# A change to a kernel

A Trainium2 kernel in raw Bass. Each change is traced through the code before it is run; then its result is given, and at the end why.

## The inputs

From the reference program:

~~~python
D_MODEL = 1024
BATCH = 1
SEQ = 256
DEPTH = 1
EPS = 1e-6
GDN_HEADS = 4
GDN_DK = 128
GDN_DV = 128
CONV_K = 4
CHUNK = 64
SWA_HEADS = 8
SWA_DH = 64
DILATED_BRANCHES = ((128, 1), (512, 4), (2048, 16))
SWA_BLOCK = 128
REL_BUCKETS = 32
REL_MAX_DIST = 2048
N_EXPERTS = 32
TOP_K = 4
D_FF = D_MODEL
SWIGLU_LIMIT = 7.0
SWIGLU_ALPHA = 1.702
MOE_BLOCK = 256
IN_WIDTHS = (GDN_HEADS * GDN_DK, GDN_HEADS * GDN_DK, GDN_HEADS * GDN_DV, GDN_HEADS * GDN_DV,
             GDN_HEADS, GDN_HEADS, SWA_HEADS * SWA_DH, SWA_HEADS * SWA_DH, SWA_HEADS * SWA_DH)
IN_DIM = sum(IN_WIDTHS)
CONV_DIM = 2 * GDN_HEADS * GDN_DK + GDN_HEADS * GDN_DV
MIX_WIDTH = GDN_HEADS * GDN_DV + SWA_HEADS * SWA_DH
kernel_name = 'hymba_gdn_dilated_swa_moe'
_drawn_inputs = setup_inputs
def setup_inputs(seed: int = 0) -> dict:
    key = jax.random.key(seed)
    ks = jax.random.split(key, 18)
    f32 = jnp.float32
    L = DEPTH
    nrm = jax.random.normal
    dt = jnp.exp(jax.random.uniform(ks[5], (L, GDN_HEADS), f32, math.log(1e-3), math.log(1e-1)))
    return {
        'x': nrm(ks[0], (BATCH, SEQ, D_MODEL), f32),
        'norm1_w': 1.0 + 0.05 * nrm(ks[1], (L, D_MODEL), f32),
        'w_in': nrm(ks[2], (L, D_MODEL, IN_DIM), f32) * D_MODEL ** -0.5,
        'conv_w': nrm(ks[3], (L, CONV_K, CONV_DIM), f32) * CONV_K ** -0.5,
        'a_log': jnp.log(jax.random.uniform(ks[4], (L, GDN_HEADS), f32, 1.0, 16.0)),
        'dt_bias': dt + jnp.log(-jnp.expm1(-dt)),
        'gdn_norm_w': 1.0 + 0.05 * nrm(ks[6], (L, GDN_DV), f32),
        'q_norm_w': 1.0 + 0.05 * nrm(ks[7], (L, SWA_DH), f32),
        'k_norm_w': 1.0 + 0.05 * nrm(ks[8], (L, SWA_DH), f32),
        'rel_bias': 0.5 * nrm(ks[9], (REL_BUCKETS, SWA_HEADS), f32),
        'w_out': nrm(ks[10], (L, MIX_WIDTH, D_MODEL), f32) * MIX_WIDTH ** -0.5,
        'norm2_w': 1.0 + 0.05 * nrm(ks[11], (L, D_MODEL), f32),
        'w_router': nrm(ks[12], (L, D_MODEL, N_EXPERTS), f32) * D_MODEL ** -0.5,
        'b_router': 0.01 * nrm(ks[13], (L, N_EXPERTS), f32),
        'w_gate_up': nrm(ks[14], (L, N_EXPERTS, D_MODEL, 2 * D_FF), f32) * D_MODEL ** -0.5,
        'b_gate_up': 0.01 * nrm(ks[15], (L, N_EXPERTS, 2 * D_FF), f32),
        'w_down': nrm(ks[16], (L, N_EXPERTS, D_FF, D_MODEL), f32) * D_FF ** -0.5,
        'b_down': 0.01 * nrm(ks[17], (L, N_EXPERTS, D_MODEL), f32),
    }
def setup_inputs(seed=0):
    import zlib
    import numpy as np
    out = dict(_drawn_inputs(seed))
    spreads = {}
    factors = {'k_norm_w': 4.171, 'b_gate_up': 8.0, 'b_down': 8.0}
    for name, (base, spread) in spreads.items():
        noise = np.random.default_rng([zlib.crc32(name.encode()), seed]).standard_normal(out[name].shape)
        drawn = base * np.exp(spread * noise) if base else spread * noise
        out[name] = __import__('jax').numpy.asarray(drawn.astype(out[name].dtype))
    for name, factor in factors.items():
        out[name] = (out[name] * factor).astype(out[name].dtype)
    return out
~~~

## The kernel

This version passes the check below. Parts that the changes do not touch are left out, as marked.

~~~python
import math
from contextlib import ExitStack
import concourse.bass as bass
import numpy as np
from concourse import mybir
ALU = mybir.AluOpType
ACT = mybir.ActivationFunctionType
AX_X = mybir.AxisListType.X
F32 = mybir.dt.float32
I32 = mybir.dt.int32
U32 = mybir.dt.uint32
P = 128
EPS = 1e-6
HG, DK = 4, 128
HS, DH = 8, 64
CONV_K = 4
BRANCHES = ((128, 1), (512, 4), (2048, 16))
REL_BUCKETS, REL_MAX_DIST = 32, 2048
N_EXP, TOP_K = 32, 4
LIMIT, ALPHA = 7.0, 1.702
# ... lines 21 to 26 stand in the diff
    near = REL_BUCKETS // 2
    n = np.maximum(dist, 0)
    far = near + (np.log(np.maximum(n, 1) / near) / math.log(REL_MAX_DIST / near)
# ... lines 30 to 63 left out
def evacuated(user):
    return (RING + list(LATE_UNITS)).index(user) + 1
def z_bank(user):
    return LATE_UNITS[user] if user in LATE_UNITS else 5 + RING.index(user) % 3
class Tally:
    def __init__(self, eng, sem):
        self.eng, self.sem, self.n = eng, sem, 0
    def mark(self, ins):
        ins.then_inc(self.sem, 1)
        self.n += 1
    def step(self, ins):
        self.mark(ins)
        self.eng.wait_ge(self.sem, self.n)
def hybrid_layer(nc, x, norm1_w, w_in, conv_w, a_log, dt_bias, gdn_norm_w, q_norm_w, k_norm_w,
                 rel_bias, w_out, norm2_w, w_router, b_router, w_gate_up, b_gate_up, w_down,
                 b_down, dist_table, out):
    S, D = x.shape[1], x.shape[2]
    T = S // P
    KT = D // P
    C_GDN = 3 * HG * DK
    C_GATE, C_BA = C_GDN, C_GDN + HG * DK
# ... lines 85 to 89 left out
    with ExitStack() as ctx:
        def sb(name, shape, dt=F32):
            return ctx.enter_context(nc.sbuf_tensor(name, shape, dt))
        def sem(name):
            return ctx.enter_context(nc.semaphore(name))
        SLOT = 2048
        ZPAD, ZSWA, MATS = 12 * (S + 4), 3 * T * 512, 6 * 512
        store = sb("store", [P, 4 * SLOT + ZPAD + ZSWA + MATS + 10 * SLOT])
        REST = 4 * SLOT + ZPAD + ZSWA + MATS
        END = REST + 8 * SLOT
        assert ZPAD + ZSWA + MATS >= 4 * SLOT + 3 * S
        hx = sb("hx", [P, T, D])
        arena1 = sb("arena1", [P, T, D])
        arena2 = store[:, END:END + KT * S].rearrange("p (k s) -> p k s", k=KT)
        nw = store[:, END + SLOT:END + SLOT + D]
        zswa = store[:, 4 * SLOT + ZPAD:4 * SLOT + ZPAD + ZSWA].rearrange("p (u n) -> p u n", n=512)
        qkT = sb("qkT", [P, 2, HS // 2, S])
        zpad = store[:, 4 * SLOT:4 * SLOT + ZPAD].rearrange("p (c s) -> p c s", c=12)
        conv = sb("conv", [P, 12, S])
        gate = sb("gate", [P, T, HG * DK])
        bias = sb("bias", [P, HS, S])
        sc = sb("sc", [P, 2, 512])
        pt = store[:, END + SLOT + D:END + 2 * SLOT].rearrange("p (g n) -> p g n", g=2)
        mats = store[:, REST - MATS:REST].rearrange("p (m n) -> p m n", n=512)
        ident = sb("ident", [P, P])
# ... lines 115 to 130 stand in the diff
        cw = sb("cw", [P, CONV_K, 12])
        nrm = sb("nrm", [P, 8, 32])
        rel = sb("rel", [REL_BUCKETS + 1, HS])
        parity = sb("parity", [1, MAXB], I32)
# ... lines 135 to 140 stand in the diff
        zpm = store[:, 4 * SLOT:4 * SLOT + 6 * 512].rearrange("p (m n) -> p m n", n=512)
        MAT = [dict(N=mats[:, 3 * t + 0], L=mats[:, 3 * t + 1], A=mats[:, 3 * t + 2],
                    D=zpm[:, 3 * t + 0], E=zpm[:, 3 * t + 1], F=zpm[:, 3 * t + 2],
                    G=a1m[:, 2 * t], H=a1m[:, 2 * t + 1], I=zswa[:, t], V=zswa[:, 2 + t])
# ... lines 145 to 157 left out
        SGT = qk[:, 1, 0:S]
        SEL = qk[:, 1, S:S + T * SLOTS].rearrange("p (t s) -> p t s", t=T)
        oh_cur = qk[:, 1, S + T * SLOTS:S + T * SLOTS + SLOTS]
        SG = qk[:, 2, 0:T * 2 * SLOTS].rearrange("p (t s) -> p t s", t=T)
# ... lines 162 to 177 left out
        bank = [ctx.enter_context(nc.psum_tensor(f"bank{i}", [P, 512], F32)) for i in range(8)]
        swa_s = [bank[5], bank[6]]
        fd_dram = nc.dram_tensor("bias_by_distance", [HS, P, TW], F32, kind="Internal").ap()
        ld_x = [sem(f"ld_x{t}") for t in range(T)]
        ld_nw, ld_ba, ld_small, ld_rel = (sem(n) for n in ("ld_nw", "ld_ba", "ld_small", "ld_rel"))
        ld_win = [sem(f"ld_win{i}") for i in range(4)]
        ld_wout, ld_nw2, ld_wr, ld_moe = sem("ld_wout"), sem("ld_nw2"), sem("ld_wr"), sem("ld_moe")
        ld_tile = [sem(f"ld_tile{i}") for i in range(6)]
        st_dist, ld_bias, st_out = sem("st_dist"), sem("ld_bias"), sem("st_out")
        consts, rel_one = sem("consts"), sem("rel_one")
# ... lines 188 to 197 stand in the diff
        l2_sq, l2_psum, l2_root, l2_done = sem("l2_sq"), sem("l2_psum"), sem("l2_root"), sem("l2_done")
        gdn_psum, gdn_dve, gdn_act = sem("gdn_psum"), sem("gdn_dve"), sem("gdn_act")
        s_psum, s_max, p_exp, p_ready, pt_psum, pt_ready, o_psum, o_ready = (
            sem(n) for n in ("s_psum", "s_max", "p_exp", "p_ready", "pt_psum", "pt_ready", "o_psum", "o_ready"))
        h_psum, h_ready, h_sq, hn_ready, hT_psum, hnT_ready = (
            sem(n) for n in ("h_psum", "h_ready", "h_sq", "hn_ready", "hT_psum", "hnT_ready"))
        lg_psum, lg_max, lg_exp, mask_ready, gates_ready, gT_psum, gT_ready = (
            sem(n) for n in ("lg_psum", "lg_max", "lg_exp", "mask_ready", "gates_ready", "gT_psum", "gT_ready"))
        cnt_psum, nb_ready, end_psum, rm_ready, rt_psum, rt_ready, tab_psum, tab_ready = (
            sem(n) for n in ("cnt_psum", "nb_ready", "end_psum", "rm_ready", "rt_psum", "rt_ready", "tab_psum",
                             "tab_ready"))
        w_used = sem("w_used")
        wgu_used, wdn_used = sem("wgu_used"), sem("wdn_used")
        g_min, sig_ready, act_ready, actT_psum, actT_ready = (
            sem(n) for n in ("g_min", "sig_ready", "act_ready", "actT_psum", "actT_ready"))
        S_ready, SG_ready, oh_ready, SGT_psum, SGT_ready = (
            sem(n) for n in ("S_ready", "SG_ready", "oh_ready", "SGT_psum", "SGT_ready"))
        zeroed, xg_psum, xg_ready, xgT_psum, xgT_ready, y_ready, acc_done, out_ready = (
            sem(n) for n in ("zeroed", "xg_psum", "xg_ready", "xgT_psum", "xgT_ready", "y_ready", "acc_done",
                             "out_ready"))
        block = ctx.enter_context(nc.Block())
        win = w_in[0].rearrange("(k p) n -> p k n", p=P)
# ... lines 220 to 225 stand in the diff
            if slot < 6:
                return REST + (slot - 4) * SLOT + odd * 8 * SLOT
            return REST + (slot - 4) * SLOT
# ... lines 229 to 231 left out
        def heads(ap, h=HG):
            return ap.rearrange("p (h n) -> p h n", h=h)
        def wide(cols, n):
            return cols.unsqueeze(2).to_broadcast([cols.shape[0], cols.shape[1], n])
        def each_head(mask):
            return mask.unsqueeze(1).to_broadcast([P, HG, P])
        def expert_tile(e_ap, tile):
            if tile < 4:
                half, m = divmod(tile, 2)
                src = w_gate_up[0][e_ap, half * 4 * P:(half + 1) * 4 * P, :]
                return src.rearrange("a (p m i) n -> p m (a i n)", p=P, m=2)[:, m]
            half = tile - 4
            src = w_down[0][e_ap, half * 4 * P:(half + 1) * 4 * P, :]
            return src.rearrange("a (p c) n -> p (a c n)", p=P)
        def tile_dst(tile, odd=0):
            return store[:, bass.ds(slot_at(2 * tile, odd), 2 * SLOT)]
        @block.sync
# ... lines 249 to 255 stand in the diff
                if j >= 4:
                    sp.wait_ge(z_psum, 2 * (j - 4) + 3)
                sp.dma_start(piece(j), win[:, :, c0:c0 + 512]).then_inc(ld_win[j % 4], 16)
                if j == 3:
                    sp.wait_ge(dist_ready, 1)
                    sp.dma_start(fd_dram, fdist.unsqueeze(1).to_broadcast([HS, P, TW])).then_inc(st_dist, 16)
# ... lines 262 to 266 left out
            for i in (3, 0, 1, 2):
                sp.wait_ge(z_psum, 2 * (3 if i == 3 else 4 + i) + 3)
# ... lines 269 to 279 left out
            sp.dma_start(tile_dst(1, 1), expert_tile(slice(1, 2), 1)).then_inc(ld_tile[1], 16)
            sp.wait_ge(gdn_dve, DVE_DONE[1, "N"])
            sp.dma_start(bdn, b_down[0]).then_inc(ld_moe, 16)
            sp.wait_ge(w_used, 1)
            sp.dma_start(tile_dst(5), expert_tile(slice(0, 1), 5)).then_inc(ld_tile[5], 16)
            sp.wait_ge(h_psum, 2 * T)
            sp.dma_start(tile_dst(4), expert_tile(slice(0, 1), 4)).then_inc(ld_tile[4], 16)
            sp.dma_start(tile_dst(0, 1), expert_tile(slice(1, 2), 0)).then_inc(ld_tile[0], 16)
            sp.wait_ge(hn_ready, 2 * T)
# ... lines 289 to 295 stand in the diff
            def load_sets(m, lag):
                e = expert_of(m + (2 - lag))
                odd = sp.value_load(parity[0:1, bass.ds(m + (2 - lag), 1)], min_val=0, max_val=1)
# ... lines 299 to 319 left out
            for i in range(2 * T):
                t, c = i // 2, slice((i % 2) * 512, (i % 2 + 1) * 512)
                sp.wait_ge(out_ready, i + 1)
                sp.dma_start(out[0, t * P:(t + 1) * P, c], hx[:, t, c]).then_inc(st_out, 16)
            sp.wait_ge(st_out, 16 * 2 * T)
# ... lines 325 to 333 stand in the diff
                             allow_small_or_imprecise_dtypes=True))
            c.mark(pool.iota(iota_b[:], [[1, MAXB]], base=0, channel_multiplier=0,
# ... lines 336 to 381 stand in the diff
            pool.wait_ge(s_psum, 6)
            pool.memset(yb, 0.0).then_inc(zeroed, 1)
# ... lines 384 to 397 stand in the diff
            for i in range(2 * T):
                t, q = divmod(i, 2)
                act.wait_ge(xT_psum, i + 1)
                xt.mark(act.copy(xnT[:, 4 * q:4 * q + 4, t * P:(t + 1) * P], heads(bank[i][:])))
# ... lines 402 to 409 left out
            for dst, src in small:
                act.dma_start(dst, src).then_inc(ld_small, 16)
            z = Tally(act, z_evac)
            def evac(u):
# ... lines 414 to 422 stand in the diff
                    z.mark(act.copy(zswa[:, u - 7], src[:]))
                else:
                    z.mark(act.copy(gate[:, u - 13], src[:]))
            def flip(u):
                a, t = divmod(u, T)
                act.wait_ge(qkT_psum, u + 1)
                act.wait_ge(dec_dve, 2)
                z.mark(act.activation(qkT[:, a, :, t * P:(t + 1) * P],
                                      heads(bank[z_bank(f"f{u}")][:]), ACT.Copy,
                                      scale=col[:, 17 + a:18 + a]))
            si = Tally(act, silu_ready)
            def silu(u):
# ... lines 435 to 476 stand in the diff
            gs, hs, ht, le = (Tally(act, q) for q in (gsilu, h_sq, hnT_ready, lg_exp))
            for kind, a, s in ORDER:
                if kind == "z":
                    evac(a)
                elif kind == "s":
                    act.wait_ge(z_evac, evacuated(14))
                    gs.mark(act.activation(gate[:], gate[:], ACT.Silu))
                elif kind == "n":
                    act.wait_ge(swa_ss, 4)
                    Tally(act, swa_root).mark(act.activation(nrm[:, 3], nrm[:, 2], ACT.Sqrt,
                                                                 bias=col[:, 0:1], scale=1.0 / DH))
                elif kind == "f":
                    flip(a)
                elif kind == "gdn":
                    m, X = MAT[a], bank[2 * a]
# ... lines 492 to 498 left out
                    elif s in ACT_STAGES:
                        act.wait_ge(gdn_psum, PE_DONE[a, s])
                        dst = {3: "E", 4: "N", 5: "E", 7: "N", 8: "E", 9: "N"}[s]
                        gdn.mark(act.copy(m[dst], X[:]))
                elif kind == "S":
# ... lines 504 to 506 left out
                    for h in range(n):
                        w = 512 // n
                        pe_.mark(act.activation(sc[:, g % 2, h * w:(h + 1) * w], sc[:, g % 2, h * w:(h + 1) * w],
                                                ACT.Exp, bias=nrm[:, 4, 8 * (g % 2) + h:8 * (g % 2) + h + 1],
                                                accum_out=nrm[:, 4, 16 + 8 * (g % 2) + h:17 + 8 * (g % 2) + h]))
# ... lines 512 to 516 left out
                elif kind == "A":
                    act.wait_ge(h_ready, 2 * a + 2)
                    st.step(act.activation(hn[:, a, :], hx[:, a, :], ACT.Square, accum_out=nrm[:, 0, a:a + 1]))
                    hs.mark(act.activation(nrm[:, 1, a:a + 1], nrm[:, 0, a:a + 1], ACT.Sqrt, bias=col[:, 0:1],
                                           scale=1.0 / D))
# ... lines 522 to 525 left out
                elif kind == "G":
                    act.wait_ge(lg_max, a + 1)
                    le.mark(act.activation(ex[a], top[a][:, 0:TOP_K], ACT.Exp, bias=nrm[:, 7, a:a + 1],
                                           accum_out=nrm[:, 7, 2 + a:3 + a]))
# ... lines 530 to 535 left out
            xr, yr, sr, gr2 = Tally(act, xg_ready), Tally(act, y_ready), Tally(act, sig_ready), Tally(act, SGT_ready)
# ... lines 537 to 541 left out
            with act.Fori(0, n_blocks) as b:
                act.wait_ge(g_min, b + 1)
                act.activation(sg, gt, ACT.Sigmoid, scale=ALPHA).then_inc(sig_ready, 1)
                act.wait_ge(SGT_psum, b + 1)
                act.copy(SGT, bank[7][:, 0:S]).then_inc(SGT_ready, 1)
                act.wait_ge(xg_psum, b + 2)
                act.copy(xg, bank[6][:]).then_inc(xg_ready, 1)
                act.wait_ge(wdn_used, 2 * b + 2)
                act.copy(yb, bank[7][:]).then_inc(y_ready, 1)
        @block.vector
        def _(dve):
# ... lines 553 to 607 stand in the diff
                    st.mark(dve.tensor_scalar(conv[:, c, :], zpad[:, c, 0:S], cw[:, 0, c:c + 1], None, ALU.mult))
                for i in range(1, CONV_K):
                    for c in pair:
                        dve.wait_ge(dve_step, st.n - 1)
                        ins = dve.scalar_tensor_tensor(out=conv[:, c, :], in0=zpad[:, c, i:i + S],
                                                       scalar=cw[:, i, c:c + 1], in1=conv[:, c, :],
                                                       op0=ALU.mult, op1=ALU.add)
                        if c == pair[1] and i == CONV_K - 1:
# ... lines 616 to 621 stand in the diff
                v = conv[:, c0:c0 + 2, :].rearrange("p c s -> p (c s)")
                l2.mark(dve.tensor_tensor(v, v, a1m[:, u], ALU.mult))
            dve.wait_ge(dec_act, 5)
            st.step(dve.tensor_tensor(gd[:, 10], gd[:, 2], gd[:, 7], ALU.mult))
# ... lines 626 to 630 left out
            for kind, a, s in ORDER:
# ... lines 632 to 685 left out
                if kind == "gdn":
                    t, m = a, MAT[a]
                    X, Y, Z = bank[2 * t], bank[2 * t + 1], bank[4]
# ... lines 689 to 697 stand in the diff
                        st.step(dve.tensor_tensor(heads(m["G"]), heads(m["D"]), each_head(ident[:]), ALU.add))
                        gdn.mark(dve.tensor_tensor(heads(m["H"]), heads(Z[:]), wide(gd[:, 2, t], P), ALU.mult))
# ... lines 700 to 711 left out
                        st.step(dve.tensor_tensor(heads(m["I"]), heads(Y[:]), wide(gd[:, 10, t], P), ALU.mult))
# ... lines 713 to 720 left out
                            st.mark(dve.tensor_tensor(heads(m["I"]), heads(Y[:]), wide(gd[:, 8, t], P), ALU.mult))
# ... lines 722 to 747 left out
                if kind == "S":
# ... lines 749 to 761 left out
                    c0 = 8 * (g % 2)
                    st.step(dve.reduce_max(nrm[:, 4, c0:c0 + n], heads(sc[:, g % 2], n), AX_X))
                    sm.mark(dve.tensor_scalar(nrm[:, 4, c0:c0 + n], nrm[:, 4, c0:c0 + n], -1.0, None, ALU.mult))
                elif kind == "T":
                    n_exp += n
                    c0 = 16 + 8 * (g % 2)
# ... lines 768 to 819 left out
            with dve.Fori(0, n_blocks) as b:
# ... lines 821 to 841 left out
                dve.tensor_tensor(gt.rearrange("q (c r) -> q r c", c=4), up.rearrange("q (r c) -> q r c", c=4),
                                  sg.rearrange("q (r c) -> q r c", c=4), ALU.mult).then_inc(act_ready, 1)
# ... lines 844 to 847 left out
            for i in range(2 * T):
                t, hf = divmod(i, 2)
                dve.wait_ge(acc_done, i + 1)
                v = hx[:, t, hf * 512:(hf + 1) * 512]
                dve.tensor_tensor(v, bank[i][:], v, ALU.add).then_inc(out_ready, 1)
# ... lines 853 to 867 stand in the diff
                if i >= 3:
                    pe.wait_ge(z_evac, i - 2)
                return bank[z_bank(user)]
            def take_shared(step):
                for users, first in ((BANK4, None), (BANK7, ("z", "f2", None))):
# ... lines 873 to 876 left out
                    if kind == "z":
                        pe.wait_ge(z_evac, evacuated(a))
                    elif kind == "gdn":
# ... lines 880 to 887 stand in the diff
                    dst = bank[z_bank(u)]
                else:
# ... lines 890 to 899 stand in the diff
                pe.wait_ge(ld_win[j % 4], 16 * (j // 4 + 1))
                w = piece(j)
                if j >= 3:
                    for k in ks:
# ... lines 904 to 923 stand in the diff
            for t in range(T):
                mm(bank[4][:, 4 * t:4 * t + 4], ucum[:], gd[:, 9, t], start=True, stop=True)
                ins = mm(bank[4][:, 8 + 4 * t:12 + 4 * t], ones[:], gd[:, 9, t], start=True, stop=True)
            Tally(pe, gc_psum).mark(ins)
            unit(3)
            gr = Tally(pe, gcrow_psum)
            for t in range(T):
                pe.wait_ge(ug_ready, HG * (t + 1))
# ... lines 932 to 947 stand in the diff
            kT = lambda t, h: conv[:, HG + h, t * P:(t + 1) * P]
            qT = lambda t, h: conv[:, h, t * P:(t + 1) * P]
            vT = lambda t, h: conv[:, 2 * HG + h, t * P:(t + 1) * P]
            hp = Tally(pe, h_psum)
            def project(i, ks):
                t, hf = divmod(i, 2)
                for k in ks:
                    lhsT = mix_gdn[:, k] if k < HG else mix_swa[:, k - HG]
                    last = mm(bank[H_BANK[i]][:], lhsT[:, t * P:(t + 1) * P],
# ... lines 957 to 968 left out
            for kind, a, s in ORDER:
# ... lines 970 to 991 left out
                if kind == "f":
                    pe.wait_ge(swa_normed, a + 1)
                    dst = ring_bank(f"f{a}")
# ... lines 995 to 1031 left out
                if kind == "gdn":
                    t, m = a, MAT[a]
                    X, Y, Z = bank[2 * t], bank[2 * t + 1], bank[4]
# ... lines 1035 to 1264 left out
~~~

## The check

Each version is built for the chip and then run in the instruction-level simulator with its race detector on. The run must end, and the outputs must be finite and agree with the reference within bounds. A version can fail by a data race, a semaphore race, a deadlock, NaN or inf, wrong values, a read of memory that it has not written, or a refusal by the build. The simulator fills memory that was never written with NaN and refuses most reads of bytes that still belong to an earlier tile.

## Change 1, to the kernel above

~~~diff
--- before.py
+++ after.py
@@ -21,6 +21,7 @@
 EARLY_BLOCKS = 8
 SLOTS = 64
 MASKED = -1e30
+FAR = 1e30
 ABSENT = 1024.0
 def distance_table(seq):
     dist = seq - 1 - np.arange(seq + P)
@@ -115,16 +116,14 @@
         ones = sb("ones", [P, P])
         ucum = sb("ucum", [P, P])
         ustr = sb("ustr", [P, P])
-        m_in = sb("m_in", [P, P])
-        m_out = sb("m_out", [P, P])
+        m_in, m_out, m_tri = (gate[:, 1, P * i:P * (i + 1)] for i in range(3))
         slot2 = sb("slot2", [P, 2, SLOTS])
         rep4 = sb("rep4", [N_EXP, P])
         iota_e = sb("iota_e", [P, N_EXP])
         iota_b = sb("iota_b", [N_EXP, MAXB])
         col = sb("col", [P, 64])
-        ba = sb("ba", [P, T, 2 * HG])
         gd = sb("gd", [P, 12, T, HG])
-        wba = sb("wba", [P, KT, 2 * HG])
+        wba = gate[:, 0, S:S + KT * N_EXP].rearrange("p (k n) -> p k n", k=KT)
         brt = sb("brt", [P, N_EXP])
         own = sb("own", [N_EXP, MAXB])
         oh4 = sb("oh4", [P, MAXB])
@@ -135,6 +134,9 @@
         nbl = sb("nbl", [1, 64], I32)
         xn, hn = arena1, arena1
         xnT, hnT = arena2, arena2
+        diag = [sc[:, t, 0:P] for t in range(T)]
+        junk = bias[:].rearrange("p h s -> p (h s)").rearrange("p (t d) -> p t d", t=T)
+        baT, fold = gate[:, 0, 0:S], nrm[:, 7, 16:16 + 2 * HG]
         mix_gdn, mix_swa = arena2[:, 0:HG], conv[:, 2 * HG:3 * HG]
         ug = arena1[:, 0, :].rearrange("p (t n) -> p t n", t=T)
         a1m = arena1[:].rearrange("p t d -> p (t d)").rearrange("p (m n) -> p m n", n=512)
@@ -188,10 +190,11 @@
         dve_step, act_step, pool_step = sem("dve_step"), sem("act_step"), sem("pool_step")
         x_sq, xn_ready, xT_psum, xnT_ready = sem("x_sq"), sem("xn_ready"), sem("xT_psum"), sem("xnT_ready")
         dist_psum, dist_ready, cw_ready = (sem(n) for n in ("dist_psum", "dist_ready", "cw_ready"))
-        z_psum, z_evac = sem("z_psum"), sem("z_evac")
+        z_psum, z_evac, ba_psum = sem("z_psum"), sem("z_evac"), sem("ba_psum")
+        ba_fold = sem("ba_fold")
         dec_dve, dec_act, g_ready, ug_ready = sem("dec_dve"), sem("dec_act"), sem("g_ready"), sem("ug_ready")
-        gc_psum, gcrow_psum, gap_ready, e_ready, emask_ready = (
-            sem(n) for n in ("gc_psum", "gcrow_psum", "gap_ready", "e_ready", "emask_ready"))
+        gc_psum, gcrow_psum, gap_ready, e_ready = (
+            sem(n) for n in ("gc_psum", "gcrow_psum", "gap_ready", "e_ready"))
         swa_sq, swa_ss, swa_root, swa_normed = sem("swa_sq"), sem("swa_ss"), sem("swa_root"), sem("swa_normed")
         qkT_psum = sem("qkT_psum")
         conv_ready, silu_ready, gsilu = sem("conv_ready"), sem("silu_ready"), sem("gsilu")
@@ -220,6 +223,8 @@
         PIECES = [512, 0, 1024, C_SWA, C_SWA + 512, C_SWA + 1024, C_GATE]
         CONV_AT = {1: 4, 2: 6, 3: 0, 4: 2, 5: 8, 6: 10}
         H_BANK = [0, 1, 5, 6]
+        L2_SQ = [sc[:, 0], sc[:, 1], a1m[:, 2], a1m[:, 3]]
+        L2_BANK = [2, 3, 0, 1]
         def slot_at(slot, odd=0):
             if slot < 4:
                 return slot * SLOT + odd * 4 * SLOT
@@ -249,7 +254,6 @@
         def _(sp):
             sp.dma_start(hx[:, 0, :], x[0, 0:P, :]).then_inc(ld_x[0], 16)
             sp.dma_start(nw[:], norm1_w.to_broadcast([P, D])).then_inc(ld_nw, 16)
-            sp.dma_start(hx[:, 1, :], x[0, P:2 * P, :]).then_inc(ld_x[1], 16)
             sp.dma_start(dtab, dist_table).then_inc(ld_rel, 16)
             sp.dma_start(cw_rows, conv_w[0].rearrange("i (c p) -> (i c) p", p=P)).then_inc(ld_rel, 16)
             for j, c0 in enumerate(PIECES):
@@ -289,7 +293,7 @@
             sp.wait_ge(lg_psum, T)
             sp.dma_start(tile_dst(2, 1), expert_tile(slice(1, 2), 2)).then_inc(ld_tile[2], 16)
             sp.wait_ge(tab_ready, 6)
-            sp.wait_ge(consts, 18)
+            sp.wait_ge(consts, 20)
             n_blocks = sp.value_load(nbl[0:1, MAXB:MAXB + 1], min_val=N_EXP, max_val=NB_MAX)
             def expert_of(b):
                 return sp.value_load(nbl[0:1, bass.ds(b, 1)], min_val=0, max_val=N_EXP - 1)
@@ -325,9 +329,21 @@
         @block.gpsimd
         def _(pool):
             c = Tally(pool, consts)
+            c.mark(pool.memset(wba[:], 0.0))
             c.mark(pool.memset(ones[:], 1.0))
             c.mark(pool.memset(ident[:], 0.0))
-            c.mark(pool.memset(zpad, 0.0))
+            c.mark(pool.memset(m_out[:], 0.0))
+            c.mark(pool.memset(m_tri[:], 0.0))
+            c.mark(pool.memset(col[:, 0:1], EPS))
+            c.mark(pool.memset(col[:, 1:2], EPS * DK))
+            c.step(pool.memset(col[:, 2:3], 1.0))
+            c.mark(pool.affine_select(ident[:], ident[:], [[-1, P]], ALU.not_equal, 1.0, base=0,
+                                      channel_multiplier=1))
+            c.mark(pool.memset(zpad[:, :, 0:CONV_K - 1], 0.0))
+            c.mark(pool.affine_select(ucum[:], ones[:], [[1, P]], ALU.is_ge, 0.0, base=0,
+                                      channel_multiplier=-1))
+            c.mark(pool.affine_select(ustr[:], ones[:], [[1, P]], ALU.is_gt, 0.0, base=0,
+                                      channel_multiplier=-1))
             c.mark(pool.iota(slot2[:], [[0, 2], [1, SLOTS]], base=0, channel_multiplier=0,
                              allow_small_or_imprecise_dtypes=True))
             c.mark(pool.iota(iota_e[:], [[1, N_EXP]], base=0, channel_multiplier=0,
@@ -336,46 +352,25 @@
                              allow_small_or_imprecise_dtypes=True))
             c.mark(pool.iota(col[:, 8:9], [[0, 1]], base=0, channel_multiplier=1,
                              allow_small_or_imprecise_dtypes=True))
-            c.mark(pool.memset(m_out[:], -1.0))
             c.mark(pool.iota(parity[:].rearrange("p (h o) -> p h o", o=2), [[0, MAXB // 2], [1, 2]], base=0,
                              channel_multiplier=0))
-            c.mark(pool.memset(col[:, 0:1], EPS))
-            c.mark(pool.memset(col[:, 1:2], EPS * DK))
-            c.step(pool.memset(col[:, 2:3], 1.0))
-            c.mark(pool.affine_select(ident[:], ident[:], [[-1, P]], ALU.not_equal, 1.0, base=0,
-                                      channel_multiplier=1))
-            c.mark(pool.affine_select(ucum[:], ones[:], [[1, P]], ALU.is_ge, 0.0, base=0,
-                                      channel_multiplier=-1))
-            c.mark(pool.affine_select(ustr[:], ones[:], [[1, P]], ALU.is_gt, 0.0, base=0,
-                                      channel_multiplier=-1))
-            c.step(pool.affine_select(m_out[:], m_out[:], [[-1, P]], ALU.is_gt, 0.0, base=0,
+            c.step(pool.affine_select(m_out[:], m_out[:], [[-1, P]], ALU.is_gt, FAR, base=0,
                                       channel_multiplier=1))
             c.step(pool.affine_select(m_in[:].rearrange("p (b n) -> p b n", n=16),
                                       m_out[:].rearrange("p (b n) -> p b n", n=16),
-                                      [[16, P // 16], [0, 16]], ALU.is_ge, 0.0, base=15,
+                                      [[16, P // 16], [0, 16]], ALU.is_ge, FAR, base=15,
                                       channel_multiplier=-1))
-            c.step(pool.tensor_tensor(m_out[:], m_out[:], m_in[:], ALU.subtract))
-            em, st = Tally(pool, emask_ready), Tally(pool, pool_step)
-            for t in range(T):
-                m = MAT[t]
-                pool.wait_ge(e_ready, 2 * t + 2)
-                pool.wait_ge(dec_act, 3)
-                st.step(pool.tensor_tensor(heads(m["L"]), heads(m["N"]), wide(gd[:, 2, t], P), ALU.mult))
-                st.step(pool.tensor_tensor(heads(m["N"]), heads(m["L"]), each_head(m_in[:]), ALU.mult))
-                st.step(pool.tensor_tensor(heads(m["L"]), heads(m["L"]), each_head(m_out[:]), ALU.mult))
-                em.mark(pool.tensor_tensor(heads(m["A"]), heads(m["A"]), each_head(ucum[:]), ALU.mult))
-            l2, sq = Tally(pool, l2_sq), Tally(pool, swa_sq)
-            for u in range(4):
-                pool.wait_ge(silu_ready, u + 1)
-                if u >= 2:
-                    pool.wait_ge(l2_psum, u - 1)
-                c0 = CONV_AT[u + 1]
-                v = conv[:, c0:c0 + 2, :].rearrange("p c s -> p (c s)")
-                l2.mark(pool.tensor_tensor(sc[:, u % 2], v, v, ALU.mult))
+            c.mark(pool.affine_select(m_out[:].rearrange("p (b n) -> p b n", n=16),
+                                      m_out[:].rearrange("p (b n) -> p b n", n=16),
+                                      [[-16, P // 16], [0, 16]], ALU.is_gt, FAR, base=-15,
+                                      channel_multiplier=1))
+            c.mark(pool.affine_select(m_tri[:], m_tri[:], [[1, P]], ALU.is_ge, -FAR, base=0,
+                                      channel_multiplier=-1))
+            sq = Tally(pool, swa_sq)
             for u in range(2 * T):
                 pool.wait_ge(z_evac, evacuated(u + 7))
                 if u < 2:
-                    pool.wait_ge(l2_psum, u + 3)
+                    pool.wait_ge(l2_psum, u + 1)
                 else:
                     pool.wait_ge(swa_ss, u - 1)
                 sq.mark(pool.tensor_tensor(sc[:, u % 2], zswa[:, u], zswa[:, u], ALU.mult))
@@ -384,14 +379,17 @@
             pool.memset(SGT, 0.0).then_inc(zeroed, 1)
         @block.scalar
         def _(act):
-            act.dma_start(wba[:], win[:, :, C_BA:C_BA + 2 * HG]).then_inc(ld_ba, 16)
+            act.dma_start(hx[:, 1, :], x[0, P:2 * P, :]).then_inc(ld_x[1], 16)
             act.dma_start(rel[0:REL_BUCKETS, :], rel_bias).then_inc(ld_rel, 16)
+            act.wait_ge(consts, 1)
+            act.dma_start(wba[:, :, 0:2 * HG], win[:, :, C_BA:C_BA + 2 * HG]).then_inc(ld_ba, 16)
             st = Tally(act, act_step)
-            act.wait_ge(consts, 12)
+            act.wait_ge(consts, 8)
+            st.mark(act.activation(nrm[:, 0, 8:9], col[:, 2:3], ACT.Sqrt))
             xs = Tally(act, x_sq)
             for t in range(T):
                 act.wait_ge(ld_x[t], 16)
-                st.step(act.activation(xn[:, t, :], hx[:, t, :], ACT.Square, accum_out=nrm[:, 0, t:t + 1]))
+                st.step(act.activation(junk[:, t, :], hx[:, t, :], ACT.Square, accum_out=nrm[:, 0, t:t + 1]))
                 xs.mark(act.activation(nrm[:, 1, t:t + 1], nrm[:, 0, t:t + 1], ACT.Sqrt, bias=col[:, 0:1],
                                        scale=1.0 / D))
             xt = Tally(act, xnT_ready)
@@ -414,9 +412,9 @@
                 act.wait_ge(z_psum, {1: 1, 0: 2}.get(u, u + 1))
                 src = bank[z_bank(u)]
                 if u == 0:
-                    z.mark(act.copy(ba[:], src[:, 0:T * 8].rearrange("p (t n) -> p t n", t=T)))
+                    z.mark(act.copy(baT, src[:, 0:S]))
                 elif u <= 6:
-                    act.wait_ge(consts, 12)
+                    act.wait_ge(consts, 10)
                     z.mark(act.copy(zpad[:, CONV_AT[u]:CONV_AT[u] + 2, 3:3 + S],
                                     src[:].rearrange("p (c s) -> p c s", c=2)))
                 elif u <= 12:
@@ -435,42 +433,55 @@
                 act.wait_ge(conv_ready, u)
                 v = conv[:, CONV_AT[u]:CONV_AT[u] + 2, :]
                 si.mark(act.activation(v, v, ACT.Silu))
+            l2q = Tally(act, l2_sq)
+            def square(u):
+                act.wait_ge(silu_ready, si.n)
+                v = conv[:, CONV_AT[u]:CONV_AT[u] + 2, :].rearrange("p c s -> p (c s)")
+                l2q.mark(act.activation(L2_SQ[u - 1], v, ACT.Square))
             da = Tally(act, dec_act)
+            er = Tally(act, e_ready)
+            def decays(t):
+                act.wait_ge(gap_ready, 2 + t)
+                er.mark(act.activation(MAT[t]["N"], MAT[t]["N"], ACT.Exp, scale=-1.0))
+                er.mark(act.activation(MAT[t]["L"], MAT[t]["L"], ACT.Exp, scale=-1.0))
+                er.mark(act.activation(MAT[t]["A"], MAT[t]["A"], ACT.Exp))
             evac(1)
             evac(0)
             act.wait_ge(dec_dve, 1)
             act.wait_ge(ld_small, 16 * 8)
-            st.step(act.activation(gd[:, 4], gd[:, 3], ACT.Abs))
-            st.step(act.activation(gd[:, 4], gd[:, 4], ACT.Exp, scale=-1.0))
+            st.step(act.activation(gd[:, 10:12], gd[:, 3:5], ACT.Abs))
+            st.step(act.activation(gd[:, 10:12], gd[:, 10:12], ACT.Exp, scale=-1.0))
             da.mark(act.activation(gd[:, 0, 0], gd[:, 0, 0], ACT.Exp))
-            da.mark(act.activation(gd[:, 4], gd[:, 4], ACT.Ln, bias=1.0))
-            da.mark(act.activation(gd[:, 2], ba[:, :, 0:HG], ACT.Sigmoid))
+            da.mark(act.activation(gd[:, 10:12], gd[:, 10:12], ACT.Ln, bias=1.0))
+            silu(1)
+            square(1)
+            evac(2)
+            silu(2)
+            square(2)
+            evac(3)
+            silu(3)
+            square(3)
+            evac(4)
+            act.wait_ge(g_ready, T)
+            da.mark(act.activation(gd[:, 2], gd[:, 4], ACT.Exp, scale=-1.0))
             act.wait_ge(gap_ready, 1)
             da.mark(act.activation(gd[:, 7], gd[:, 5], ACT.Exp))
             da.mark(act.activation(gd[:, 8], gd[:, 6], ACT.Exp))
-            evac(2)
-            er = Tally(act, e_ready)
             for t in range(T):
-                act.wait_ge(gap_ready, 2 + t)
-                er.mark(act.activation(MAT[t]["N"], MAT[t]["N"], ACT.Exp, scale=-1.0))
-                er.mark(act.activation(MAT[t]["A"], MAT[t]["A"], ACT.Exp))
-            evac(3)
-            silu(1)
-            silu(2)
-            evac(4)
-            silu(3)
+                decays(t)
+            silu(4)
+            square(4)
             evac(5)
-            silu(4)
-            evac(6)
             lr = Tally(act, l2_root)
             for u in range(4):
                 act.wait_ge(l2_psum, u + 1)
                 q = u >= 2
-                st.mark(act.activation(a1m[:, u], bank[u][:], ACT.Ln, bias=col[:, 1:2] if q else col[:, 0:1],
+                st.mark(act.activation(a1m[:, u], bank[L2_BANK[u]][:], ACT.Ln, bias=col[:, 1:2] if q else col[:, 0:1],
                                        scale=float(DK) if q else 1.0))
             act.wait_ge(act_step, st.n)
             for u in range(4):
                 lr.mark(act.activation(a1m[:, u], a1m[:, u], ACT.Exp, scale=-0.5))
+            evac(6)
             silu(5)
             silu(6)
             gdn, pe_, pr = Tally(act, gdn_act), Tally(act, p_exp), Tally(act, pt_ready)
@@ -553,55 +564,34 @@
             st = Tally(dve, dve_step)
             Tally(dve, rel_one).mark(dve.memset(rel[REL_BUCKETS:REL_BUCKETS + 1, :], 1.0))
             dve.wait_ge(ld_nw, 16)
+            dve.wait_ge(consts, 9)
             xr = Tally(dve, xn_ready)
             for t in range(T):
+                dve.wait_ge(ld_x[t], 16)
+                xr.mark(dve.tensor_tensor(xn[:, t, :], hx[:, t, :], nw[:], ALU.mult))
                 dve.wait_ge(x_sq, t + 1)
                 st.step(dve.reciprocal(nrm[:, 1, 2 + t:3 + t], nrm[:, 1, t:t + 1]))
-                xr.mark(dve.scalar_tensor_tensor(out=xn[:, t, :], in0=hx[:, t, :], scalar=nrm[:, 1, 2 + t:3 + t],
-                                                 in1=nw[:], op0=ALU.mult, op1=ALU.mult))
+                xr.mark(dve.tensor_scalar(diag[t], ident[:], nrm[:, 1, 2 + t:3 + t], None, ALU.mult))
+            dve.wait_ge(consts, 20)
+            st.mark(dve.tensor_scalar(own[:], iota_b[:], col[0:N_EXP, 8:9], None, ALU.is_equal))
+            st.mark(dve.tensor_copy(rep4[:].rearrange("e (c f) -> e c f", c=4),
+                                    ident[0:N_EXP, 0:N_EXP].unsqueeze(1).to_broadcast([N_EXP, 4, N_EXP])))
+            dd = Tally(dve, dec_dve)
+            Tally(dve, ba_fold).mark(dve.reduce_sum(
+                fold, ident[:].rearrange("p (c f) -> p f c", c=4)[:, 0:2 * HG, :], AX_X))
             dve.wait_ge(dist_psum, 1)
             Tally(dve, dist_ready).mark(dve.tensor_copy(fdist, bank[4][0:HS, 0:TW]))
             cwr = Tally(dve, cw_ready)
             cwr.step(dve.tensor_copy(cw[:].rearrange("p i c -> p (i c)"), bank[4][:, TW:TW + CONV_K * 12]))
-            dve.wait_ge(consts, 18)
-            st.mark(dve.tensor_scalar(own[:], iota_b[:], col[0:N_EXP, 8:9], None, ALU.is_equal))
-            st.mark(dve.tensor_copy(rep4[:].rearrange("e (c f) -> e c f", c=4),
-                                    ident[0:N_EXP, 0:N_EXP].unsqueeze(1).to_broadcast([N_EXP, 4, N_EXP])))
-            dd = Tally(dve, dec_dve)
-            dve.wait_ge(z_evac, evacuated(0))
+            dve.wait_ge(ba_psum, 1)
             dve.wait_ge(ld_small, 16 * 8)
-            dd.step(dve.tensor_tensor(gd[:, 3], ba[:, :, HG:2 * HG],
+            ba = bank[3][:, 0:T * 2 * HG].rearrange("p (t n) -> p t n", t=T)
+            st.mark(dve.tensor_scalar(gd[:, 4], ba[:, :, 0:HG], -1.0, None, ALU.mult))
+            dd.mark(dve.tensor_tensor(gd[:, 3], ba[:, :, HG:2 * HG],
                                       gd[:, 1, 0].unsqueeze(1).to_broadcast([P, T, HG]), ALU.add))
-            dd.step(dve.tensor_scalar(col[:, 17:18], col[:, 17:18], DH ** -0.5, None, ALU.mult))
-            st.step(dve.tensor_scalar(gd[:, 9], gd[:, 3], 0.0, None, ALU.max))
-            dve.wait_ge(dec_act, 2)
-            st.step(dve.tensor_tensor(gd[:, 9], gd[:, 9], gd[:, 4], ALU.add))
-            gr = Tally(dve, g_ready)
-            for t in range(T):
-                gr.step(dve.scalar_tensor_tensor(out=gd[:, 9, t], in0=gd[:, 9, t], scalar=-1.0,
-                                                 in1=gd[:, 0, 0], op0=ALU.mult, op1=ALU.mult))
-            ur = Tally(dve, ug_ready)
-            dve.wait_ge(xT_psum, 2 * T)
-            dve.wait_ge(consts, 18)
-            for t in range(T):
-                for h in range(HG):
-                    ur.mark(dve.tensor_scalar(ug[:, t, h * P:(h + 1) * P], ucum[:], gd[:, 9, t, h:h + 1], None,
-                                              ALU.mult))
-            gp = Tally(dve, gap_ready)
-            dve.wait_ge(gc_psum, 1)
-            st.step(dve.tensor_copy(gd[:, 5], bank[4][:, 0:8].rearrange("p (t h) -> p t h", t=T)))
-            gp.mark(dve.tensor_tensor(gd[:, 6], bank[4][:, 8:16].rearrange("p (t h) -> p t h", t=T), gd[:, 5],
-                                      ALU.subtract))
-            for t in range(T):
-                dve.wait_ge(gcrow_psum, t + 1)
-                for h in range(HG):
-                    row, mine = bank[t][:, h * P:(h + 1) * P], gd[:, 5, t, h:h + 1]
-                    dve.tensor_scalar(MAT[t]["N"][:, h * P:(h + 1) * P], row, mine, 0.0, ALU.subtract, ALU.max)
-                    last = dve.tensor_scalar(MAT[t]["A"][:, h * P:(h + 1) * P], row, mine, 0.0,
-                                             ALU.subtract, ALU.min)
-                gp.mark(last)
+            dd.mark(dve.tensor_scalar(col[:, 17:18], col[:, 17:18], DH ** -0.5, None, ALU.mult))
             cr, l2 = Tally(dve, conv_ready), Tally(dve, l2_done)
-            for u in range(1, 7):
+            def convolve(u):
                 dve.wait_ge(z_evac, evacuated(u))
                 pair = (CONV_AT[u], CONV_AT[u] + 1)
                 for c in pair:
@@ -616,6 +606,42 @@
                             cr.mark(ins)
                         else:
                             st.mark(ins)
+            convolve(1)
+            dve.wait_ge(dec_act, 2)
+            st.step(dve.scalar_tensor_tensor(out=gd[:, 3:5], in0=gd[:, 3:5], scalar=0.0, in1=gd[:, 10:12],
+                                             op0=ALU.max, op1=ALU.add))
+            gr = Tally(dve, g_ready)
+            for t in range(T):
+                gr.step(dve.scalar_tensor_tensor(out=gd[:, 9, t], in0=gd[:, 3, t], scalar=-1.0,
+                                                 in1=gd[:, 0, 0], op0=ALU.mult, op1=ALU.mult))
+            ur = Tally(dve, ug_ready)
+            dve.wait_ge(xT_psum, 2 * T)
+            for t in range(T):
+                for h in range(HG):
+                    ur.mark(dve.tensor_scalar(ug[:, t, h * P:(h + 1) * P], ucum[:], gd[:, 9, t, h:h + 1], None,
+                                              ALU.mult))
+            convolve(2)
+            gp = Tally(dve, gap_ready)
+            dve.wait_ge(gc_psum, 1)
+            st.step(dve.tensor_copy(gd[:, 5], bank[4][:, 0:8].rearrange("p (t h) -> p t h", t=T)))
+            gp.mark(dve.tensor_tensor(gd[:, 6], bank[4][:, 8:16].rearrange("p (t h) -> p t h", t=T), gd[:, 5],
+                                      ALU.subtract))
+            st.step(dve.tensor_tensor(gd[:, 11], gd[:, 5], gd[:, 4], ALU.subtract))
+            convolve(3)
+            for t in range(T):
+                dve.wait_ge(gcrow_psum, t + 1)
+                for h in range(HG):
+                    c, row = slice(h * P, (h + 1) * P), bank[t][:, h * P:(h + 1) * P]
+                    dve.scalar_tensor_tensor(out=MAT[t]["N"][:, c], in0=row, scalar=gd[:, 11, t, h:h + 1],
+                                             in1=m_in[:], op0=ALU.subtract, op1=ALU.max)
+                    dve.scalar_tensor_tensor(out=MAT[t]["L"][:, c], in0=row, scalar=gd[:, 11, t, h:h + 1],
+                                             in1=m_out[:], op0=ALU.subtract, op1=ALU.max)
+                    last = dve.scalar_tensor_tensor(out=MAT[t]["A"][:, c], in0=row, scalar=gd[:, 5, t, h:h + 1],
+                                                    in1=m_tri[:], op0=ALU.subtract, op1=ALU.min)
+                gp.mark(last)
+            convolve(4)
+            convolve(5)
+            convolve(6)
             for u in range(4):
                 dve.wait_ge(l2_root, u + 1)
                 c0 = CONV_AT[u + 1]
@@ -689,9 +715,10 @@
                     if s in PE_STAGES:
                         dve.wait_ge(gdn_psum, PE_DONE[t, s])
                     if s == 1:
-                        dve.wait_ge(emask_ready, t + 1)
-                        st.mark(dve.tensor_tensor(m["N"], X[:], m["N"], ALU.mult))
-                        st.mark(dve.tensor_tensor(m["L"], X[:], m["L"], ALU.mult))
+                        dve.wait_ge(e_ready, 3 * (t + 1))
+                        for k in "NL":
+                            st.mark(dve.scalar_tensor_tensor(out=m[k], in0=X[:], scalar=-1.0, in1=m[k],
+                                                             op0=ALU.mult, op1=ALU.mult))
                         gdn.mark(dve.tensor_tensor(m["A"], Y[:], m["A"], ALU.mult))
                     elif s == 2:
                         st.step(dve.tensor_copy(m["D"], X[:]))
@@ -853,15 +880,18 @@
         @block.tensor
         def _(pe):
             mm, tp = pe.matmul, pe.transpose
-            pe.wait_ge(consts, 18)
+            pe.wait_ge(consts, 2)
+            for _ in range(6):
+                mm(bank[7][:, 0:S], ones[:], ones[:].unsqueeze(1).to_broadcast([P, 2, P]), start=True, stop=True)
             xt = Tally(pe, xT_psum)
             for i in range(2 * T):
                 t, q = divmod(i, 2)
-                pe.wait_ge(xn_ready, t + 1)
+                pe.wait_ge(xn_ready, 2 * t + 2)
                 for k in range(4):
-                    ins = tp(bank[i][:, k * P:(k + 1) * P], xn[:, t, (4 * q + k) * P:(4 * q + k + 1) * P],
-                             ident[:])
+                    ins = mm(bank[i][:, k * P:(k + 1) * P], xn[:, t, (4 * q + k) * P:(4 * q + k + 1) * P],
+                             diag[t], start=True, stop=True)
                 xt.mark(ins)
+            pe.wait_ge(consts, 20)
             z = Tally(pe, z_psum)
             def ring_bank(user):
                 i = RING.index(user)
@@ -880,8 +910,8 @@
                         pe.wait_ge(gdn_dve, DVE_DONE[a, s])
                     elif kind:
                         pe.wait_ge(pt_ready if kind == "T" else o_ready, a + 1)
-            def unit(u, ks=range(KT)):
-                if ks[0]:
+            def unit(u, ks=range(KT), cs=(0, 1)):
+                if ks[0] or cs[0]:
                     dst = bank[z_bank(u)]
                 elif u in LATE_UNITS:
                     take_shared(("z", u, None))
@@ -890,10 +920,9 @@
                     dst = ring_bank(u)
                 if u == 0:
                     pe.wait_ge(ld_ba, 16)
-                    for t in range(T):
-                        for k in range(KT):
-                            ins = mm(dst[:, 8 * t:8 * t + 8], xnT[:, k, t * P:(t + 1) * P], wba[:, k, :],
-                                     start=k == 0, stop=k == KT - 1)
+                    for k in range(KT):
+                        c = N_EXP * (k % 4)
+                        ins = mm(dst[c:c + N_EXP, 0:S], wba[:, k, :], xnT[:, k, :], start=k < 4, stop=k >= 4)
                     z.mark(ins)
                     return
                 j, half = divmod(u - 1, 2)
@@ -904,20 +933,25 @@
                         ins = mm(dst[:], xnT[:, k, half * P:(half + 1) * P], w[:, k, :],
                                  start=k == 0, stop=k == KT - 1)
                 else:
-                    for c in range(2):
+                    for c in cs:
                         c0 = (2 * half + c) * P
                         for k in range(KT):
                             ins = mm(dst[:, c * S:(c + 1) * S], w[:, k, c0:c0 + P], xnT[:, k, :],
                                      start=k == 0, stop=k == KT - 1)
-                if ks[-1] == KT - 1:
+                if ks[-1] == KT - 1 and cs[-1] == 1:
                     z.mark(ins)
             pe.wait_ge(xnT_ready, 2 * T)
             unit(1)
+            unit(0)
             pe.wait_ge(ld_rel, 48)
             pe.wait_ge(rel_one, 1)
             mm(bank[4][0:HS, 0:TW], rel[:], dtab, start=True, stop=True)
             Tally(pe, dist_psum).mark(tp(bank[4][:, TW:TW + CONV_K * 12], cw_rows, ident[0:CONV_K * 12, 0:CONV_K * 12]))
-            unit(0)
+            pe.wait_ge(ba_fold, 1)
+            pe.wait_ge(z_evac, evacuated(0))
+            for t in range(T):
+                ins = mm(bank[3][:, 8 * t:8 * t + 8], baT[:, t * P:(t + 1) * P], fold, start=True, stop=True)
+            Tally(pe, ba_psum).mark(ins)
             unit(2)
             pe.wait_ge(g_ready, T)
             pe.wait_ge(cw_ready, 1)
@@ -932,16 +966,18 @@
                 gr.mark(mm(bank[t][:], ones[:], ug[:, t, :], start=True, stop=True))
             l2 = Tally(pe, l2_psum)
             def l2_sum(u):
-                pe.wait_ge(gap_ready, 3)
+                if u >= 2:
+                    pe.wait_ge(gap_ready, u)
                 pe.wait_ge(l2_sq, u + 1)
-                l2.mark(mm(bank[u][:], ones[:], sc[:, u % 2], start=True, stop=True))
-            for u in (4, 5):
-                unit(u)
+                l2.mark(mm(bank[L2_BANK[u]][:], ones[:], L2_SQ[u], start=True, stop=True))
+            unit(4)
+            unit(5)
             l2_sum(0)
             l2_sum(1)
-            unit(6)
             l2_sum(2)
+            unit(6, cs=(0,))
             l2_sum(3)
+            unit(6, cs=(1,))
             qt = Tally(pe, qkT_psum)
             gdn = Tally(pe, gdn_psum)
             sp_, pp, op = Tally(pe, s_psum), Tally(pe, pt_psum), Tally(pe, o_psum)
~~~

### Trace

1. The hunks, in order.
 - Adds FAR.
 - m_in, m_out and m_tri move into gate[:, 1, 0:384]; wba becomes gate[:, 0, 256:512]; ba disappears.
 - diag goes in sc, junk in bias, baT in gate[:, 0, 0:256], fold in nrm[:, 7, 16:24].
 - ba_psum and ba_fold come in; emask_ready goes.
 - L2_SQ and L2_BANK are added.
 - The x[1] load moves to the scalar queue.
 - SP waits consts 20.
 - gpsimd: constants reordered, mask products and squares removed.
 - scalar: Abs/Exp/Ln on gd[:, 10:12], square(), decays() with three exps.
 - vector: diag, fold, convolve() interleaved, three masked differences per head.
 - stage 1 of gdn waits e_ready 3(t+1).
 - tensor: six extra matmuls, matmul by diag, unit 0 in column tiles, a fold matmul, split unit 6.

2. Count of consts. The old list is ones 1, ident 2, zpad 3, slot2 4, iota_e 5, iota_b 6, col8 7, m_out 8, parity 9, col 10 to 12, ident 13, ucum 14, ustr 15, m_out 16, m_in 17, m_out 18. It ends at 18, as the old waits say. The new list is wba 1, ones 2, ident 3, m_out 4, m_tri 5, col0 6, col1 7, col2 8, ident select 9, zpad 10, ucum 11, ustr 12, slot2 13, iota_e 14, iota_b 15, col8 16, parity 17, m_out 18, m_in 19, m_out 20, m_tri select 21. The waits in SP, vector and tensor say 20. The last increment is 21.

3. Who needs number 21? It is `c.mark(pool.affine_select(m_tri[:], m_tri[:], ..., -FAR, ...))`. The reader is vector's `in1=m_tri[:], op0=ALU.subtract, op1=ALU.min`. Vector's only waits on consts are 9 and 20. Value 20 is reached when the second m_out select ends, with the m_tri select not necessarily finished.

4. Could another chain cover it? Before the read, vector waits, besides consts and its own counts, on ld_nw, ld_x, x_sq, dist_psum, ba_psum, ld_small, z_evac, dec_act, xT_psum, gc_psum and gcrow_psum. Those come from scalar, tensor and DMAs. Tensor waits consts 2 and 20; scalar waits 1, 8 and 10. After the m_tri select, gpsimd first increments swa_sq, following `pool.wait_ge(z_evac, evacuated(u + 7))`, which belongs to the units after 6. Scalar evacuates those only in ORDER, after the decays, so swa_sq cannot precede the mask read. Some scalar lines (402 to 409) are left out; they stand at the `small` loads, and nothing printed there concerns consts. No printed edge joins the m_tri select to the vector read. In time the select probably ends well earlier, so values may be right, yet nothing orders the pair.

5. Other counts. Scalar's wait 8 covers col0 to col2; wait 10 covers the zpad padding; tensor's wait 2 covers ones. Vector's wait 9 covers ident before diag, and tensor reads diag after xn_ready 2t+2, that is 2 and 4. Those hold.

6. Does the beta fold work? Unit 0 writes quadrants c = 0, 32, 64, 96 with k<4 starting and k>=4 stopping. The Trainium skill's PSUM page says groups in different quadrants of one bank are independent, so each start clears only its own. wba is zeroed (consts 1) before its load, so columns 8 to 31 are zero. fold has a one where p mod 32 = f. The matmul baT by fold sums the four quadrants, giving [128, 8] per t. ba_fold and z_evac guard it. Bank 3 was emptied earlier under xnT_ready 4.

7. Do the decays agree? gd[:, 4] becomes softplus(-b), and exp of its negative is sigmoid(b). gd[:, 11] = gc - softplus(-b), so exp(-(row - gd11)) carries beta. Keep sets: m_out first p > j, m_in p <= 16b+15, m_out then p > 16b+15, m_tri j >= p. Masked entries meet exp(-1e30) = 0. Stage 1's -1.0 replaces the sign once held by m_out. dec_act counts 1, 2, 3, 4, 5, matching the wait for 5; e_ready counts 3 per t.

8. Is reused storage free? L2_SQ[2] and [3] lie in arena1 row 1, while ug is row 0, and xn row 1 was read before xT_psum 4. Banks 2, 3, 0, 1: bank 0 is written after gap_ready 2, bank 1 after gap_ready 3. The Ln into a1m[:, 2] follows l2_psum 3, past the matmul that read it. gpsimd overwrites sc 0 after l2_psum 1 and sc 1 after 2. Junk in bias is finished before x_sq 2, which precedes dist_ready and so st_dist; the bias load itself is unprinted.

9. Can the interleaving lock? Trip 1: convolve(1) needs evac 1, silu(1) needs convolve(1), evac 2 follows. g_ready needs dec_act 2, issued before silu(1). The middle trip, convolve(3), needs unit 3, which tensor issues before waiting ug_ready; ug was written before convolve(2). Last: l2_sum(3) needs square(4), after evac 4 and convolve(4); evac 6 follows the four roots, and unit 6's second half follows l2_sum(3). No cycle appears.

10. Weighing. Arithmetic, banks and order elsewhere hold. The one certain defect is the twenty-first consts increment: gpsimd's write of m_tri has no ordering with vector's first masked difference at t = 0, h = 0. The absence of that edge does not depend on timing, so a race detector should report it, before any value comparison.

Verdict before the run: it fails with a data race (chance of passing: 6 in 100).

### Result

The version failed with a data race.

~~~text
RaceCondition: Single-core race (core 0)
READ(gate) without proper synchronization with prior op WRITE(gate) which is Pool instruction #26, but this READ is only synchronized with Pool instructions through #25.
Prior Instruction I-460 :  PL TensorScalarAffineSelect out=[dt.float32@gate_set+768:[[1024, 128], [1, 128]]] in=[R[Pool_val_-246811958_461], dt.float32@gate_set+768:[[1024, 128], [1, 128]]] base=0 pattern=[[1, 128]] channel_multiplier=-1 compare_op=AluOpType.is_ge fill_value=nan  update:S[consts]++1
Current Instruction I-847 : DVE TensorScalarPtr out=[dt.float32@store_set+15408:[[37936, 128], [1, 128]]] in=[dt.float32@bank0_set:[[512, 128], [1, 128]], dt.float32@gd_set+40:[[96, 128], [1, 1]], dt.float32@gate_set+768:[[1024, 128], [1, 128]]] op0=AluOpType.subtract reverse0=False op1=AluOpType.min reverse1=False apply_transpose=False is_tensor_scalar_addr=False is_scalar_tensor_tensor=True is_tensor_tensor_scan=False negate_second_output=False 
~~~

## Trying a fix

Steps 2 to 4 found this fault. The write, Pool #26 (I-460), is the `m_tri` select, the twenty-first `consts` increment, at `gate` element 512 + 256 = 768. I-847 reads it. Vector's `dve.wait_ge(consts, 20)` reaches #25 only; it must count 21.

~~~diff
--- before.py
+++ after.py
@@ -573,5 +573,5 @@
                 st.step(dve.reciprocal(nrm[:, 1, 2 + t:3 + t], nrm[:, 1, t:t + 1]))
                 xr.mark(dve.tensor_scalar(diag[t], ident[:], nrm[:, 1, 2 + t:3 + t], None, ALU.mult))
-            dve.wait_ge(consts, 20)
+            dve.wait_ge(consts, 21)
             st.mark(dve.tensor_scalar(own[:], iota_b[:], col[0:N_EXP, 8:9], None, ALU.is_equal))
             st.mark(dve.tensor_copy(rep4[:].rearrange("e (c f) -> e c f", c=4),
~~~

Count 21 puts the `m_tri` select before every vector read of the three masks. Gpsimd waits on no other engine before that increment, so the larger count closes no cycle. Tensor and SP read no `m_tri`, so their 20 suffices. Scalar overwrites the masks in `gate` only after `gap_ready` 3, which now carries the edge too. The remaining risk is a second fault in the left-out parts or in the reused storage, hidden by this first race. Chance of passing: 85 in 100.

The patched version passed the check.

The pass confirms that vector's missing wait was the fault the check met, and that the other two waits for 20 do not need raising here; the patched version was not run on a chip. The patch cures the fault with one edge and keeps the whole change. It gives up only vector's freedom to go past that wait, from `own` on, before the `m_tri` select ends. `pe.wait_ge(consts, 21)` is another place, untested: vector's later wait for `dist_psum` would carry the order to the read.

## Why change 1 failed

The deciding rule, from the message, is that a read must be synchronized with the prior write. Before the change, `consts` ended at 18, the number its last waits named, and gpsimd applied the masks itself behind its own `step` waits.

The Trainium skill's architecture page calls unsynced concurrent access to the same memory a real hazard. Whether the read would come too early on a chip was not measured, but in the changed version no semaphore guarantees that the select has ended before it.

The trace in hindsight. The forecast was right. Steps 2 to 4 decided it: 21 increments against a wait for 20, and no other chain. Two details are false. Step 1 says "m_in, m_out and m_tri move"; `m_tri` is new, only the other two existed before. Step 10 names "vector's first masked difference at t = 0, h = 0"; that one reads `m_in`, the second reads `m_out`, and the third reads `m_tri`. Step 4's remark on the unprinted scalar lines, and step 8's on the bias load, rest on left-out code. The patched version changes one `consts` wait, so its pass also settles, for the simulator, the doubts on the fold, the decays, the reused storage and deadlock.

To carry over. When a change adds or reorders increments on a shared setup semaphore, recount every one and check that each consumer waits for at least the number of the last write it reads, here 21 and not 20, or is ordered after that write by another chain of waits.
